# A change to a kernel

A Trainium2 kernel in Tile. Each change is traced through the code before it is run; then its result is given, and at the end why.

## The inputs

From the reference program:

~~~python
D_MODEL = 1024
BATCH = 1
SEQ = 512
DEPTH = 2
GRID_W = 64
CTX_LEN = 256
HEAD_DIM = 64
ATTN_W = D_MODEL // 2
N_Q_HEADS = ATTN_W // HEAD_DIM
N_KV_HEADS = max(1, N_Q_HEADS // 4)
GQA_GROUP = N_Q_HEADS // N_KV_HEADS
KV_W = N_KV_HEADS * HEAD_DIM
ROPE_AXIS_DIM = HEAD_DIM // 2
ROPE_THETA = 10000.0
Q_BLOCK = 128
FOURIER_W = D_MODEL // 4
FOURIER_GROUPS = 4
FOURIER_GROUP_DIM = FOURIER_W // FOURIER_GROUPS
HYENA_W = D_MODEL - ATTN_W - FOURIER_W
HYENA_BANDS = 16
HYENA_EMB = 1 + 2 * HYENA_BANDS
HYENA_FILTER_W = 64
HYENA_FAST_DECAY = 0.3
HYENA_SLOW_DECAY = 1.5
HYENA_TARGET = 1e-2
MIX_W = ATTN_W + FOURIER_W + HYENA_W
Q0 = 0
K0 = ATTN_W
V0 = K0 + KV_W
F0 = V0 + KV_W
H0 = F0 + FOURIER_W
IN_W = H0 + 3 * HYENA_W
D_FF = int(math.ceil(8 * D_MODEL / 3 / 128)) * 128
NORM_EPS = 1e-6
DEPTH_2 = 1
N_HEADS_DIL = D_MODEL // (2 * HEAD_DIM)
N_HEADS_NA = D_MODEL // (2 * HEAD_DIM)
WIDTH_DIL = N_HEADS_DIL * HEAD_DIM
WIDTH_NA = N_HEADS_NA * HEAD_DIM
NA_Q_ROWS = 4
def setup_inputs(seed=0):
    out = dict(first_inputs(seed))
    for name, value in second_inputs(seed + 1).items():
        if name != "x":
            out[name + "_2"] = value
    return out
def setup_inputs(seed=0):
    import zlib
    import numpy as np
    out = dict(_drawn_inputs(seed))
    spreads = {}
    factors = {'g_q': 8.0,
     'g_k': 8.0,
     'b_hy_conv': 7.871,
     'hy_b1': 2.955,
     'hy_fr1': 8.0,
     'hy_b2': 3.051,
     'hy_fr2': 8.0,
     'b_ffn_conv': 2.693,
     'g_out_dil_2': 3.976,
     'g_out_na_2': 4.962,
     'norm_ffn_g_2': 3.495,
     'b_group_2': 8.0,
     'b_router_2': 8.0,
     'norm_final_g_2': 2.915}
    for name, (base, spread) in spreads.items():
        noise = np.random.default_rng([zlib.crc32(name.encode()), seed]).standard_normal(out[name].shape)
        drawn = base * np.exp(spread * noise) if base else spread * noise
        out[name] = jnp.asarray(drawn.astype(out[name].dtype))
    for name, factor in factors.items():
        out[name] = (out[name] * factor).astype(out[name].dtype)
    return out
~~~

## The kernel

This version passes the check below. Parts that the changes do not touch are left out, as marked.

~~~python
import math
from collections import deque
from contextlib import contextmanager
import numpy as np
import concourse.bass as bass
import concourse.tile as tile
from concourse import mybir
F32 = mybir.dt.float32
F32R = mybir.dt.float32r
I32 = mybir.dt.int32
BF16 = mybir.dt.bfloat16
AF = mybir.ActivationFunctionType
ALU = mybir.AluOpType
AX = mybir.AxisListType
# ... lines 15 to 24 left out
    hi = np.ldexp(np.round(m * 4096.0) / 4096.0, e)
    r = v - hi
    m, e = np.frexp(r)
    lo = np.ldexp(np.round(m * 4096.0) / 4096.0, e)
# ... lines 29 to 43 left out
    hf, hi, tf = [], [], []
# ... lines 45 to 50 left out
    hf, hi = (np.stack(_split(np.stack(t, 1))).reshape(2, 128, 1024) for t in (hf, hi))
# ... lines 52 to 84 left out
    ac = ((tok % 64).astype(f)[:, None] * inv[None]).astype(np.float64)
# ... lines 86 to 126 left out
    I = {k: np.asarray(v) for k, v in I.items()}
# ... lines 128 to 189 left out
    for o, cb, k0, nk in ((0, 1, 0, 384), (384, 0, 0, 256), (640, 3, 256, 256)):
        k = k0 + np.arange(nk)
        kc, kr = k // 8, k % 8
# ... lines 193 to 201 left out
class FM:
    def __init__(s, K, nb, c=True, name="f"):
# ... lines 204 to 213 left out
    def xb(s, p, kb):
        return s.x[p][kb // 2][:, kb % 2]
    def cb(s, p, kb):
        return s.c[p][kb // s.cn][:, kb % s.cn]
# ... lines 218 to 225 left out
class Kern:
    def __init__(K, tc, A, off, out, dbg=None):
        K.tc, K.nc, K.A, K.off, K.out = tc, tc.nc, A, off, out
        K.dbg = dbg or {}
        K.n = 0
        K.bal = 0.0
        K.gate = None
        K.marks = []
    def pg(K, shape, dt, name):
        return K.pp.tile(shape, dt, tag="pg", name=name)
    def bank(K, shape, dt=F32, name="ps", tag="b"):
        return K.ps.tile(shape, dt, tag=tag, name=name, bufs=K.PS[tag])
    @contextmanager
    def psum(K, **tags):
        with K.tc.tile_pool(name="ps", bufs=1, space=PSUM, reuse_waits="tile") as K.ps:
            K.PS = tags
            yield
    def sm(K, shape, name, dt=F32, bufs=4):
        return K.sp.tile(shape, dt, tag=name, name=name, bufs=bufs)
    def t2(K, shape, name, dt=F32):
        return K.sq.tile(shape, dt, tag="t2", name=name, bufs=K.B_t2)
    def te(K, shape, name, dt=F32):
        return K.sq.tile(shape, dt, tag="te", name=name, bufs=K.B_te)
    def v(K, name, a=0, b=None):
        o, n = K.off[name]
        return K.cv[:, o + a:o + (n if b is None else b)]
    def phase(K, name):
        K.marks.append((name, K.nc.cur_bb.bb.instructions[-1].name))
# ... lines 254 to 260 left out
        K.lastmm = mm(out, st[1], mv[0], start=False, stop=stop)
    def wload(K, src, pg=None, off=None, pool=False):
# ... lines 263 to 268 left out
        if pg:
            hi, lo = pg([128, 1024], F32R, "whx"), pg([128, 1024], F32R, "wlx")
        else:
            hi = K.wp.tile([128, 1024], F32R, tag="whi", name="whi", bufs=K.NW)
            lo = K.wp.tile([128, 1024], F32R, tag="wlo", name="wlo", bufs=K.NW)
        nc.scalar.activation(hi, raw, AF.Copy)
        (nc.gpsimd if pool else nc.vector).tensor_tensor(lo, raw, hi.bitcast(F32), op=ALU.subtract)
# ... lines 276 to 279 left out
    def split(K, hi, lo, src, eng=None):
        nc = K.nc
        nc.scalar.activation(hi, src, AF.Copy)
        (eng or nc.vector).tensor_tensor(lo, src, hi.bitcast(F32), op=ALU.subtract)
    def rsqrt(K, v, n, mul, add, name="rs", bufs=4):
        nc = K.nc
        s = K.sm([128, n], name + "s", bufs=bufs)
        nc.vector.tensor_scalar(s, v, mul, add, op0=ALU.mult, op1=ALU.add)
# ... lines 288 to 290 left out
    def setup(K):
        nc, A = K.nc, K.A
        nv = A["cv"].shape[1]
        K.cv = K.cp.tile([128, nv], F32, name="cv")
        nc.sync.dma_start(K.cv, A["cv"])
        K.ident = K.cp.tile([128, 128], F32, name="ident")
        nc.sync.dma_start(K.ident, A["ident"])
        K.identr = K.cp.tile([128, 128], F32R, name="identr")
        nc.vector.tensor_copy(K.identr, K.ident)
        K.nf = 0
        K.sgn = K.cp.tile([128, 19], F32, name="sgn")
        nc.sync.dma_start(K.sgn, A["sgn"])
        K.alt = K.cp.tile([128, 4, 4], F32R, name="alt")
        nc.vector.tensor_copy(K.alt.rearrange("p a b -> p (a b)"), K.sgn[:, 0:16])
        K.hyrn = [[None, None], [None, None]]
        K.hyk = [[None, None], [None, None]]
        K.hyq = [[None, None], [None, None]]
        K.cs = K.cp.tile([128, 8, 32], F32, name="cs")
# ... lines 309 to 311 left out
        K.mhalf = K.cp.tile([128, 16], F32, name="mhalf")
        nc.vector.memset(K.mhalf, -0.5)
        K.md = [[K.dp.tile([2, 1024], F32, name=f"md{i}{g}") if g in (2, 5) else None for g in range(6)] for i in range(2)]
        K.mc = [[None if g in (2, 5) else K.cp.tile([128, 8, 2], F32, name=f"mc{i}{g}") for g in range(6)] for i in range(2)]
        K.xd = K.dp.tile([768, 1024], F32, name="xd")
    def setup3(K):
        K.rope = K.cp.tile([128, 2, 4, 64], F32, name="rope")
        K.nc.sync.dma_start(K.rope.rearrange("p a b c -> p (a b c)"), K.A["rope"])
    def xsrc(K, tb, first):
        if first:
# ... lines 322 to 327 stand in the diff
            for k in range(8):
                w = K.rm.tile([128, 1024], F32, tag="rawm", name="wm", bufs=K.NRM) if ahead else K.pg([128, 1024], F32, "wm")
                d = nc.sync.dma_start(w, A["wmod"][i, k * 128:k * 128 + 128, g * 1024:g * 1024 + 1024])
                if ahead:
                    K.gated(d, K.modmm0)
# ... lines 333 to 338 stand in the diff
            nc.vector.tensor_tensor(mr, ps, bm[:, 0], op=ALU.add)
            if g in (1, 4):
                nc.vector.scalar_tensor_tensor(mr, mr, 1.0, bm[:, 1], op0=ALU.add, op1=ALU.mult)
            elif g in (2, 5):
                nc.vector.tensor_tensor(mr, mr, bm[:, 1], op=ALU.mult)
            if g in (2, 5):
                for r in range(2):
                    for t in range(4):
                        nc.sync.dma_start(K.md[i][g][r:r + 1, t * 256:t * 256 + 256], mr[32 * t + r:32 * t + r + 1, :])
            else:
                pt = K.bank([128, 2, 128], name="mpt", tag=tag)
                for h in range(2):
# ... lines 351 to 356 stand in the diff
        return t
    def mrow(K, i, g, tb):
        r = 0 if tb < 4 else 1
        return K.row(K.md[i][g][r:r + 1, :], f"mod{g}")
    def sumsq(K, src, ss):
        junk = K.sp.tile([128, 1024], BF16, tag="junk", name="junk", bufs=1)
        K.nc.scalar.activation(junk, src, AF.Square, accum_out=ss)
    def to_h(K, xs, tb0, h, cols, dst=None):
        nc = K.nc
        ss = K.sm([128, 2], "ss")
        for j, x in enumerate(xs):
# ... lines 368 to 370 left out
        for j, x in enumerate(xs):
            t = dst[j] if dst else K.pg([128, 1024], F32, "xn")
            nc.vector.tensor_scalar(t, x, r[:, j:j + 1], None, op0=ALU.mult)
            xn.append(t)
# ... lines 375 to 377 left out
        for kp in range(4):
            ps = K.bank([128, 2, 256], name="tps", tag="T")
            for q in range(2):
# ... lines 381 to 383 left out
                if g == "x":
                    hi, lo = (h.x[p][kp][:, q, c0:c0 + 256] for p in range(2))
                else:
                    hi, lo = (h.c[p][kp // 2][:, k % 4, :] for p in range(2))
# ... lines 388 to 400 left out
    def gated(K, ins, gate=None):
        gate = gate or K.gate
        if gate is not None:
            K.tc.add_manual_dep(ins.ins, gate.ins.name,
                                mybir.DependencyInfo(mybir.DependencyClass.NoSync, mybir.DependencyReason.DATA), reason="gate")
        return ins
    def ldr(K, shape, name, src, pg=None):
# ... lines 408 to 419 left out
    def butterfly(K, X, sg, names, pg=None):
        A, B = X
        pg = pg or K.pg
        Va = pg([128, 2, 2, 256], F32, names + "a")
        Vb = pg([128, 2, 2, 256], F32, names + "b")
        add, sub = ALU.add, ALU.subtract
# ... lines 426 to 433 left out
    def sums(K, P, names, pg=None):
# ... lines 435 to 446 left out
        nc.vector.tensor_scalar(a, ps, b, fr, op0=ALU.add, op1=ALU.mult)
# ... lines 448 to 458 left out
        return K.wp.tile(shape, dt, tag="whi", name=name, bufs=K.NW)
    def wlo(K, shape, dt, name):
        return K.wp.tile(shape, dt, tag="wlo", name=name, bufs=K.NW)
# ... lines 462 to 502 left out
    def filter(K, i, g, h2, w3, dec, hf):
        nc = K.nc
        n = 256 if g else 512
        nb = n // 128
# ... lines 507 to 528 left out
        for b in range(nb):
# ... lines 530 to 532 left out
            rb = (nb - b) % nb
# ... lines 534 to 549 left out
        for cb in range(2):
# ... lines 551 to 554 left out
        K.hyrn[i][g] = rn
# ... lines 556 to 559 left out
        K.hyq[i][g] = e
        sc = float(nb) / (2 * n)
        for b in range(nb):
            rb = (nb - b) % nb
            op = ALU.add if b == 0 else ALU.subtract
            nc.vector.tensor_tensor(e[:, :, nb - 1 + b], al[:, :, 0, b], al[:, :, 1, rb], op=op)
        nc.vector.tensor_scalar(e[:, :, nb - 1:2 * nb - 1], e[:, :, nb - 1:2 * nb - 1], sc, None, op0=ALU.mult)
        nc.vector.tensor_scalar(e[:, :, 0:nb - 1], e[:, :, nb:2 * nb - 1], -1.0, None, op0=ALU.mult)
        if nb == 4:
            V = K.butterfly(K.sums(Fs, "ksum", K.whi), 1, "kv", K.whi)
        else:
            t = K.whi([128, 2, 2, 256], F32, "kva")
            nc.vector.tensor_tensor(t[:, 0], Fs[0], Fs[1], op=ALU.add)
            nc.vector.tensor_tensor(t[:, 1], Fs[0], Fs[1], op=ALU.subtract)
            V = [t]
        kd = K.dp.tile([len(V), 128, 1024], F32, name=f"hyk{i}{g}")
        K.hyk[i][g] = kd
        for j, t in enumerate(V):
            nc.sync.dma_start(kd[j], t.rearrange("p a b c -> p (a b c)"))
        yield
    def dwconv(K, dst, ps, w, n):
        nc = K.nc
        nc.scalar.activation(dst, ps, AF.Identity, scale=w[1], bias=w[3])
        nc.vector.scalar_tensor_tensor(dst[:, 1:n], ps[:, 0:n - 1], w[0], dst[:, 1:n], op0=ALU.mult, op1=ALU.add)
        nc.vector.scalar_tensor_tensor(dst[:, 0:n - 1], ps[:, 1:n], w[2], dst[:, 0:n - 1], op0=ALU.mult, op1=ALU.add)
    def fm_prod(K, h, w, g, tag="b"):
        n = 512 if g == "x" else 256
        ps = K.bank([128, n], name="fps", tag=tag)
# ... lines 588 to 594 stand in the diff
        q = K.qkv_tiles(i)
        T1 = K.t2([128, 2, 4, 64], "rt1")
        T2 = K.t2([128, 2, 4, 64], "rt2")
        for s, nm in enumerate((f"gq{i}", f"gk{i}")):
# ... lines 599 to 607 left out
        def run(n=1):
            for _ in range(n):
                if side:
                    side.popleft()()
# ... lines 612 to 617 stand in the diff
                    ps = K.bank([128, 512], name="qps", tag="q")
                    for k in range(8):
# ... lines 620 to 626 left out
        for tb in range(6):
            ps = K.bank([128, 256], name="kvps", tag="q")
            for k in range(8):
# ... lines 630 to 643 stand in the diff
                side.extend(K.k_steps(i, q, kr[1], 1, T1, T2))
        K.fd = K.dp.tile([6, 128, 1024], F32, name=f"fd{i}")
        for b in range(2):
            w = K.wk(K.wload(A["win"][i, 6 + b]), 128)
            for g in gs:
                n = 512 if g == "x" else 256
                ps = K.fm_prod(h, w, g)
                hi, lo = (K.te([128, 512], "fs", F32R)[:, :n] for p in range(2))
                K.split(hi, lo, ps)
                for p, t in enumerate((hi, lo)):
# ... lines 654 to 659 stand in the diff
        for b in (0, 1, 2, 4, 3, 5):
            w = K.wk(K.wload(A["win"][i, 8 + b]), 128)
            for g in gs:
# ... lines 663 to 670 left out
                else:
                    b2 = b - 4
# ... lines 673 to 679 stand in the diff
        zv = z.rearrange("p t h (a b c) -> p t h a b c", a=2, b=2)
        xv = x.rearrange("p t h (a b c) -> p t h a b c", a=2, b=2)
        tv = tv.rearrange("p t (a b c) -> p t a b c", a=2, b=2)
        T, H = shape
# ... lines 684 to 691 left out
    def q_steps(K, i, q, ps, tb, T1, T2):
# ... lines 693 to 698 left out
        def s1():
            nc.scalar.activation(x2.rearrange("p a b -> p (a b)"), ps, AF.Copy)
            nc.scalar.activation(y2.rearrange("p a b -> p (a b)"), ps, AF.Square)
            nc.vector.tensor_reduce(ss, y2, axis=AX.X, op=ALU.add)
# ... lines 703 to 712 left out
        def s3():
            c0 = (tb % 4) * 128
            for hq in range(2):
# ... lines 716 to 719 left out
                pt = K.bank([128, 4, 128], F32R, "qtp", tag="T")
# ... lines 721 to 728 left out
    def k_steps(K, i, q, x, c, T1, T2):
        nc = K.nc
        T = 2 if c else 4
# ... lines 732 to 750 left out
        def s3(tb):
            t = K.t2([128, 2, 2, 2, 64], "kt", F32R)
            yv = y[:, tb].unsqueeze(2).to_broadcast([128, 2, 2, 64])
            nc.scalar.activation(t[:, 0], yv, AF.Copy)
            nc.vector.tensor_tensor(t[:, 1], yv, t[:, 0].bitcast(F32), op=ALU.subtract)
            pt = K.bank([128, 4, 128], F32R, "ktp", tag="T")
            for a in range(2):
                for hh in range(2):
                    nc.tensor.transpose(pt[:, 2 * a + hh], t[:, a, hh].rearrange("p a b -> p (a b)"), K.identr)
            for a in range(2):
                dst = ((q.KHc, q.KLc) if c else (q.KHx, q.KLx))[a]
                K.ev(dst[:, :, tb * 128:tb * 128 + 128], pt[:, 2 * a:2 * a + 2].bitcast(F32))
        return [s1, s2] + [(lambda tb=tb: s3(tb)) for tb in range(T)]
    def qkv_tiles(K, i):
        class Q:
            pass
        q = Q()
        q.Qx = [K.pg([128, 2, 512], F32R, f"qs{b}") for b in range(4)]
        q.Qc = [K.pg([128, 4, 256], F32R, f"qsc{b}") for b in range(2)] if i == 0 else None
        q.KHx = K.pg([128, 2, 512], F32R, "khx")
# ... lines 771 to 781 stand in the diff
        return t.rearrange({3: "p a b -> p (a b)", 4: "p a b c -> p (a b c)", 5: "p a b c d -> p (a b c d)"}[len(t.shape)])
    def ev(K, dst, src):
        K.n += 1
        if K.n % 2:
            K.nc.scalar.activation(dst, src, AF.Copy)
        else:
            K.nc.vector.tensor_copy(dst, src)
    def attn_unit(K, q, main, extra, vmain, vextra, dst, f32=False):
        nc = K.nc
        parts = 2 if extra else 1
        mx = K.sm([128, 2, 2], "mx")
        E, sp = [], []
        for j in range(2):
            n, kh, kl, bias, _ = main[j]
            s = K.bank([128, 512], name="sps", tag="S")[:, :n]
            nc.tensor.matmul(s, q[j], kh, start=True, stop=False)
            nc.tensor.matmul(s, q[j], kl, start=False, stop=True)
            e = K.te([128, 512], "E")[:, :n]
            if bias is None:
                nc.vector.tensor_reduce(mx[:, 0, j:j + 1], s, axis=AX.X, op=ALU.max, negate=True)
            else:
                nc.vector.tensor_tensor_reduce(out=e, in0=s, in1=bias, scale=-1.0, scalar=1e38, op0=ALU.add, op1=ALU.min,
                                               accum_out=mx[:, 0, j:j + 1])
                s = e
            E.append(e)
            sp.append(s)
# ... lines 808 to 817 left out
        sm = K.sm([128, 2, 2], "smx")
        for j in range(2):
            nc.scalar.activation(E[j], sp[j], AF.Exp, bias=nm[:, j:j + 1], scale=1.0 if main[j][3] is None else -1.0,
                                 accum_out=sm[:, 0, j:j + 1])
# ... lines 822 to 825 left out
        rr = K.sm([128, 2], "rr")
        nc.vector.reciprocal(rr, sm[:, 0])
        nb = len(vmain)
        if f32:
# ... lines 830 to 832 left out
            po = K.bank([128, 128], name="po", tag="o")
            for j in range(2):
                p = K.pg([128, 6, 128], F32, "ptf")
                for t, e, n in ((p[:, 0:4], E[j], 4), (p[:, 4:6], ex[:, j], 2)):
                    pt = K.bank([128, 4, 128], name="ptp", tag="T")[:, :n]
# ... lines 838 to 844 left out
        hi = K.pg([128, 4, 256], F32R, "pth")
        lo = K.pg([128, 4, 256], F32R, "ptl")
        for j in range(2):
# ... lines 848 to 851 left out
            pt = K.bank([128, 4, 128], name="ptp", tag="T")
# ... lines 853 to 856 left out
        if extra:
            for j in range(2):
                nc.gpsimd.tensor_tensor(ex[:, j], ex[:, j], rr[:, j:j + 1].to_broadcast([128, 256]), op=ALU.mult)
            pt = K.bank([128, 2, 2, 128], name="ptx", tag="T")
# ... lines 861 to 864 left out
            v = pt.rearrange("p b j c -> p b (j c)")
            K.split(xl[:, 0], xl[:, 1], v)
        po = K.bank([128, 256], name="po", tag="o")
        mm = []
        for b in range(nb):
            js = [j for j in range(2) if main[j][4] <= b < main[j][4] + main[j][0] // 128]
            c = slice(js[0] * 128, js[-1] * 128 + 128)
            for t in (hi, lo):
                mm.append((po[:, c], vmain[b], t[:, b, c], len(js)))
        if extra:
            for b in range(2):
                for p in range(2):
                    mm.append((po, vextra[b], xl[:, p, b], 2))
        mm.sort(key=lambda t: -t[3])
        for j, (o, v, t, _) in enumerate(mm):
            K.mark = nc.tensor.matmul(o, v, t, start=(j == 0), stop=(j == len(mm) - 1))
        t = K.t2([64, 256], "pvl")
        nc.scalar.activation(t, po[64:128], AF.Copy)
        dst(po[0:64], t)
    @staticmethod
    def drive(main, side, n):
        for _ in main:
            for _ in range(n):
                next(side, None)
        for _ in side:
# ... lines 890 to 921 stand in the diff
        Fc = None if last else K.ldr([128, 2, 2, 256], "Fc", K.fd[2], pg)
        bd = K.ldr([128, 2, 2, 128], "bd", A["bd64"], pg)
        wf = t2([128, 2, 256], "wf")
        nc.sync.dma_start(wf.rearrange("p a b -> p (a b)"), A["wfour"][i])
        wr = pg([128, 2, 2, 256], F32R, "wr")
        K.split(wr[:, 0], wr[:, 1], wf)
        tf = [[K.ldr([128, 2, 384], f"tf{p}{j}", A["ftab"][2 * p + j], pg) for j in range(2)] for p in range(2)]
        W = pg([128, 2, 512], F32R, "Wh"), pg([128, 2, 512], F32R, "Wl")
        for b in range(2):
# ... lines 931 to 934 left out
            K.split(W[0][:, b], W[1][:, b], ps)
        yield
        for g in (["x"] if last else ["x", "c"]):
            nb = 4 if g == "x" else 2
            ab = []
            for r in range(nb):
# ... lines 941 to 946 left out
                K.split(tl[0][:, r % 2], tl[1][:, r % 2], ps)
                ab.append((tl[0][:, r % 2], tl[1][:, r % 2]))
                if r % 2:
                    yield
            for ob in range(2):
                P = {}
                for r0 in range(0, nb, 2):
                    ps = K.bank([128, 2, 256], name="yps")
                    for j in range(2):
                        r = r0 + j
                        cls = r * (4 // nb)
                        for s in range(2):
                            st = tuple(ab[r][z][:, s * 256 + ob * 128:s * 256 + ob * 128 + 128] for z in range(2))
                            c0 = 128 if s == 0 else 0
# ... lines 961 to 977 stand in the diff
                    m = 2.0 ** 0.5
                    y = y[:, 0:256]
                    e = t2([128, 128], "foe")
                    nc.scalar.activation(e, P[0][:, 0:128], AF.Copy, scale=m)
                    nc.vector.scalar_tensor_tensor(y[:, 0:128], P[1][:, 0:128], m, e, op0=ALU.mult, op1=ALU.add)
                    nc.vector.scalar_tensor_tensor(y[:, 128:256], P[1][:, 0:128], -m, e, op0=ALU.mult, op1=ALU.add)
                K.split(out.part(0, ob, g), out.part(1, ob, g), y)
                yield
    def hyena(K, i, out, last, pg, t2):
        nc, A = K.nc, K.A
        hf = [K.ldr([128, 4, 2, 128], f"hf{p}", A["hftab"][p], pg) for p in range(2)]
        hi = [K.ldr([128, 4, 2, 128], f"hi{p}", A["hitab"][p], pg) for p in range(2)]
        for gi, g in enumerate(["x"] if last else ["x", "c"]):
            if gi:
                t = pg([128, 2, 2, 256], F32, "x0uc")
                K.gated(nc.sync.dma_start(K.flat(t), K.fd[5]))
                x0, u = t[:, 0], t[:, 1]
            else:
                x0, u = pg([128, 2, 512], F32, "x0"), pg([128, 2, 512], F32, "u")
                K.gated(nc.sync.dma_start(K.flat(u), K.fd[4]))
                K.gated(nc.sync.dma_start(K.flat(x0), K.fd[3]))
# ... lines 999 to 1029 left out
            V = K.butterfly(Sm, 1, "uv", pg) if nb == 4 else Sm
# ... lines 1031 to 1094 left out
    def down(K, y, tbs, items, first, tag="b"):
        nc = K.nc
        n = len(items)
        for tb in tbs:
# ... lines 1099 to 1112 left out
    def xload(K, tbs, first):
        xs = {}
        for tb in tbs:
            xs[tb] = K.pg([128, 1024], F32, "xt")
            K.gated(K.nc.sync.dma_start(xs[tb], K.xsrc(tb, first)))
        return xs
    def pair(K, i, w, p, y, xs, h, G, cols, last=False):
        nc = K.nc
        tb = (2 * p, 2 * p + 1)
# ... lines 1122 to 1129 left out
        for j in range(2):
# ... lines 1131 to 1133 left out
            if last:
                K.dump(f"x{tb[j]}", x)
# ... lines 1136 to 1142 stand in the diff
        def taps(b):
            return [K.v(f"fc{i}{t}", b, b + 1) for t in (0, 1, 2, "b")]
        def flush(pend):
            items = []
            for act, j0 in pend:
                for b in range(2):
                    w = K.wload(A["wdown"][i, j0 + b])
                    items.append(((lambda tb, act=act, b=b: act.st(b, tb)), w))
# ... lines 1151 to 1153 left out
        for j in range(NFF):
            if j % 2 == 0:
                act = FM(K, 2, not last, "act")
            ws = [K.wk(K.wload(A["wup"][i, 2 * j + s]), 128) for s in range(2)]
            P = {}
            if j == 0:
                for g in gs:
                    for s in range(2):
                        P[g, s] = K.bank([128, 512 if g == "x" else 256], name="ups", tag="u")
                for p in range(2 if last else 3):
                    pair(p)
                    c = slice(p * 256, p * 256 + 256) if p < 2 else slice(0, 256)
                    g = "x" if p < 2 else "c"
# ... lines 1167 to 1173 stand in the diff
                for s in range(2):
                    ps = P[g, s] if j == 0 else K.fm_prod(h, ws[s], g, "u")
                    c = K.te([128, 512], "cvf")[:, :n]
                    K.dwconv(c, ps, taps(s * NFF + j), n)
                    t.append(c)
# ... lines 1179 to 1189 stand in the diff
    def cols(K, i, w, p):
        r = p // 2
        return K.mc[i][4 if w else 1][:, :, r], K.mc[i][3 if w else 0][:, :, r]
    def layer(K, i):
        nc, A = K.nc, K.A
        last = i == 1
        K.share = 0.5 if last else 0.3
        tbs = range(4) if last else range(6)
        y = {}
        m = {} if last else dict(m=1)
        tc = K.tc
# ... lines 1201 to 1207 stand in the diff
                    next(fil)
                    xs = {}
# ... lines 1210 to 1213 left out
                    K.mod(0, (1, 0), tag="q")
                    h = FM(K, 8, True, "h")
                    K.gate = K.modmm0 = K.modmm
                    for tb in range(2, 6):
                        K.gated(nc.sync.dma_start(xs[tb], K.xsrc(tb, True)))
                    K.setup3()
                    K.phase("filters0")
                    for _ in fil:
                        pass
                    def pair(p):
                        K.to_h([xs[2 * p], xs[2 * p + 1]], 2 * p, h, K.cols(0, 0, p), [xs[2 * p], xs[2 * p + 1]])
                else:
                    h = FM(K, 8, True, "h")
# ... lines 1227 to 1237 stand in the diff
                    def outA(tb, hf):
                        def f():
                            if hf == 0:
                                K.ya = K.wp.tile([128, 1024], F32, tag="raw", name="ya", bufs=K.NRAW)
                            c = slice(hf * 512, hf * 512 + 512)
                            ps = K.bank([128, 512], name="dps")
                            for k in range(4):
                                K.mm3(ps, mixA.st(k, tb), (ws[k][0][:, c], ws[k][1][:, c]), k == 0, k == 3)
                            K.ev(K.ya[:, c], ps)
# ... lines 1247 to 1249 left out
                    for n, _ in enumerate(K.attention(i, q, mixA, last)):
# ... lines 1251 to 1253 left out
                            side.extend([outA(n // 4, hf) for hf in range(2)])
                        if n == 15:
# ... lines 1256 to 1264 stand in the diff
                def fpg(shape, dt, name):
                    return fx.tile(shape, dt, tag="fx", name=name, bufs=12)
                def ft2(shape, name, dt=F32):
                    return fx.tile(shape, dt, tag="ft", name=name, bufs=4)
                def side():
# ... lines 1270 to 1282 stand in the diff
                    for tb in tbs:
                        y[tb] = K.pg([128, 1024], F32, f"y{tb}")
# ... lines 1285 to 1291 stand in the diff
                    ws = [K.wload(A["wout"][i, k]) for k in range(4)]
                    K.down(y, tbs, [((lambda tb, b=b: mixA.st(b, tb)), ws[b]) for b in range(4)], True)
                    K.gate = K.lastmm
                    K.outFH(i, y, tbs, mixF, mixH)
            with K.psum(u=4, T=3, **m):
                K.phase(f"ffn{i}")
                h2 = FM(K, 8, not last, "h2")
                K.y = {}
                def tail():
# ... lines 1301 to 1307 stand in the diff
        K.G = K.grows(i, 0, i == 1)
        K.down(y, tbs, [((lambda tb, b=b: (mixF if b < 2 else mixH).st(b % 2, tb)), ws[b]) for b in range(4)], False)
    def second(K, h):
        nc, A = K.nc, K.A
        y, xs, G = K.y, K.xs, K.G
        K.mf = [K.pg([128, 2, 512], F32, f"mf{b}") for b in range(4)]
        K.acc = [K.t2([128, 512], f"acc{b}") for b in range(2)]
        mix = FM(K, 8, False, "mix2")
        with K.psum(S=3, T=2, o=1, b=2):
            K.phase("win2")
            wv = [K.wk(K.wload(A["win2"][8 + j], K.px), 512) for j in range(4)]
            V = []
            for p in range(2):
                K.pair(1, 1, p, y, xs, h, G, (K.v("gm2"), None), True)
                for kb in (2 * p, 2 * p + 1):
# ... lines 1323 to 1325 left out
                    V.append(K.vsplit(ps))
# ... lines 1327 to 1329 left out
            T = {}
            for f in K.head_steps(0, h, T):
                f()
            for n in range(8):
                K.phase(f"head{n}")
                side = deque(K.head_steps(n + 1, h, T)) if n < 7 else deque()
                if n == 3:
                    vf = []
# ... lines 1338 to 1350 left out
                        def out(tb, half=half, ws=ws):
                            if half == 0:
                                xs[tb] = K.pg([128, 1024], F32, "x2")
                                nc.sync.dma_start(xs[tb], K.xd[tb * 128:tb * 128 + 128, :])
                            K.out2(xs[tb], mix, 2 * half, tb, ws, ro[:, tb:tb + 1])
# ... lines 1356 to 1361 left out
                if n == 3:
                    V = []
# ... lines 1364 to 1371 left out
        ps = K.bank([128, 4], name="oss")
        for tb in range(4):
# ... lines 1374 to 1383 left out
    def vsplit(K, ps):
        t = K.pg([128, 8, 2, 64], F32R, "v2")
        pv = ps.rearrange("p (h d) -> p h d", d=64)
# ... lines 1387 to 1396 left out
        ps = K.fm_prod(h, w, "x")
# ... lines 1398 to 1402 left out
    def mix_split(K, mix, b):
        f = K.mf[b // 2][:, b % 2]
        gain = K.v("gon" if b > 3 else "god", b % 4, b % 4 + 1)
        hi, lo = (mix.xb(p, b) for p in range(2))
        K.nc.scalar.activation(hi, f, AF.Copy, scale=gain)
        K.nc.vector.scalar_tensor_tensor(lo, f, gain, hi.bitcast(F32), op0=ALU.mult, op1=ALU.subtract)
    def head_steps(K, n, h, T):
        nc, A = K.nc, K.A
        br, hp = divmod(n, 4)
        T[n] = [None] * 4
        def qk(s):
# ... lines 1414 to 1416 left out
            lo = K.px([128, 2, 512], F32R, "s2l") if s else K.t2([128, 512], "qlo", F32R)
# ... lines 1418 to 1447 left out
        br, hp = divmod(n, 4)
        Q, KH, KL, bt = T
# ... lines 1450 to 1469 left out
                def dst(a, b, hh=hh):
                    r = slice(64 * hh, 64 * hh + 64)
                    nc.vector.tensor_tensor(tokv(fb[r]), locv(a), locv(b), op=ALU.add)
# ... lines 1473 to 1482 left out
    def second_tail(K, mix, xs):
# ... lines 1484 to 1489 left out
        K.eqm = K.rp.tile([128, 256], BF16, name="eqm")
        nc.scalar.activation(K.eqm, mo[:, 128:384], AF.Copy)
        lg = K.rp.tile([128, 4, 20], F32, name="rlg")
        G = K.row(A["grow"][1:2], "gfin")
        gf = K.row(A["grow"][0:1], "gf2")
        xnd = K.dp.tile([512, 1024], F32, name="xnd")
        K.yb = [K.dp.tile([n * 128 + 1, 1024], F32, name=f"yb{n}") for n in (17, 4)]
# ... lines 1497 to 1505 left out
        for tb in range(4):
# ... lines 1507 to 1512 left out
        K.wrow = wrow
        fin = K.order[-2:]
        S = K.pg([128, 2, 4, 128], F32R, "fS")
        T = {}
# ... lines 1517 to 1552 left out
        for tb in (2, 3):
            nc.gpsimd.tensor_tensor(xs[tb], xs[tb], ts[2 * tb][0], op=ALU.add)
        for tb in range(4):
# ... lines 1556 to 1569 left out
        for tb in range(4):
# ... lines 1571 to 1600 left out
        def sm(shape, name, dt=F32):
            return K.rp.tile([128] + shape, dt, name=name)
# ... lines 1603 to 1619 left out
        red(el, tmp, axis=AX.X, op=ALU.add)
# ... lines 1621 to 1654 left out
        g, hi = sm([64], "rg1"), sm([64], "rhi")
        ts(g, rk, 128.0, None, op0=ALU.is_ge)
        stt(hi, rk, 256.0, g, op0=ALU.is_ge, op1=ALU.add)
        stt(hi, rk, 384.0, hi, op0=ALU.is_ge, op1=ALU.add)
# ... lines 1659 to 1661 left out
        tt(g4, g4, d.unsqueeze(1).to_broadcast([128, 4, 16]), op=ALU.mult)
        tt(g4, g4, e16.unsqueeze(1).to_broadcast([128, 4, 16]), op=ALU.add)
        X = sm([2, 64], "rX")
        tt(X[:, 0], g, hi, op=ALU.add)
        stt(X[:, 1], hi, -128.0, rk, op0=ALU.mult, op1=ALU.add)
        P = sm([2, 2, 64], "rP")
        for c in range(2):
            tt(P[:, c], X, OH[:, c].unsqueeze(1).to_broadcast([128, 2, 64]), op=ALU.mult)
        S = sm([2, 2, 4], "rS")
# ... lines 1671 to 1686 left out
        tt(u, j7, pre.unsqueeze(1).to_broadcast([128, 7, 16]), op=ALU.is_ge)
        tt(w, j7, inc.unsqueeze(1).to_broadcast([128, 7, 16]), op=ALU.is_lt)
        tt(u, u, w, op=ALU.mult)
        tt(u, u, e16.unsqueeze(1).to_broadcast([128, 7, 16]), op=ALU.mult)
        ex = sm([7], "rex")
        red(ex, u, axis=AX.X, op=ALU.add)
        wrow = sm([7, 6], "rwr", I32)
        stt(wrow, ex.unsqueeze(2).to_broadcast([128, 7, 6]), 768.0, wc.rearrange("p (j c) -> p j c", c=6), op0=ALU.mult, op1=ALU.add)
        red(gw, ge, axis=AX.X, op=ALU.add)
# ... lines 1696 to 1745 left out
    def wconv(K, raw, pool, pg=False):
# ... lines 1747 to 1753 left out
        (nc.gpsimd if pool else nc.vector).tensor_tensor(lo, raw, hi.bitcast(F32), op=ALU.subtract)
# ... lines 1755 to 1763 left out
    def page(K, j, name, dt=F32):
        if j < 19:
            return K.pg([128, 1024], dt, name)
        return K.wp.tile([128, 1024], dt, tag="raw", name=name, bufs=K.NRAW)
# ... lines 1768 to 1871 left out
~~~

## The check

Each version is built for the chip and then run in the instruction-level simulator with its race detector on. The run must end, and the outputs must be finite and agree with the reference within bounds. A version can fail by a data race, a semaphore race, a deadlock, NaN or inf, wrong values, a read of memory that it has not written, or a refusal by the build. The simulator fills memory that was never written with NaN and refuses most reads of bytes that still belong to an earlier tile. Tile gives a tile its slot at its first write; tiles of one tag take their slots in the order in which the code first writes them, while other ready work may be reordered; a deadlock over slots is found when the kernel is built.

## Change 1, to the kernel above

~~~diff
--- before.py
+++ after.py
@@ -322,6 +322,9 @@
             return K.A["x"][tb * 128:tb * 128 + 128, :] if tb < 4 else K.A["ctx"][(tb - 4) * 128:(tb - 3) * 128, :]
         return K.xd[tb * 128:tb * 128 + 128, :]
     def mod(K, i, groups, ahead=False, tag="m"):
+        for _ in K.mod_steps(i, groups, ahead, tag):
+            pass
+    def mod_steps(K, i, groups, ahead=False, tag="m"):
         nc, A = K.nc, K.A
         for g in groups:
             ps = K.bank([128, 256], name="mps", tag=tag)
@@ -333,6 +336,8 @@
                 for t in range(4):
                     K.modmm = nc.tensor.matmul(ps[32 * t:32 * t + 32, :], K.cs[:, k, :], w[:, t * 256:t * 256 + 256],
                                      start=(k == 0), stop=(k == 7), tile_position=(0, 32 * t))
+                if k < 7:
+                    yield
             bm = K.sm([128, 2, 256], "bm", bufs=1)
             nc.sync.dma_start(bm.rearrange("p a b -> p (a b)"), A["bmod"][i, :, g])
             mr = K.sm([128, 256], "mr", bufs=1)
@@ -351,6 +356,7 @@
                     nc.tensor.transpose(pt[:, h], mr[:, h * 128:h * 128 + 128], K.ident)
                 nc.vector.tensor_copy(K.mc[i][g].rearrange("p (t h) r -> p h t r", h=2),
                                       pt.rearrange("p h (t c) -> p h t c", c=32)[:, :, :, 0:2])
+            yield
     def row(K, src, name):
         t = K.pg([128, 1024], F32, name)
         K.gated(K.nc.sync.dma_start(t, src.to_broadcast([128, 1024])))
@@ -588,7 +594,7 @@
         for k in range(8):
             K.mm3(ps, (w[0][:, k], w[1][:, k]), h.mv(k, g), k == 0, k == 7)
         return ps
-    def mixer_in(K, i, pair, h, last):
+    def mixer_in(K, i, pair, h, last, mods):
         nc, A = K.nc, K.A
         gs = ["x"] if last else ["x", "c"]
         tbs = range(4) if last else range(6)
@@ -612,6 +618,7 @@
         wq = [K.wk(K.wload(A["win"][i, j]), 512) for j in range(4)]
         for p in range(3):
             pair(p)
+            next(mods, None)
             run(4)
             for tb in (2 * p, 2 * p + 1):
                 if tb in tbs:
@@ -630,14 +637,10 @@
                 w = wkv[k // 4]
                 K.mm3(ps, h.st(k, tb), (w[0][:, k % 4], w[1][:, k % 4]), k == 0, k == 7)
             run()
+            for _ in range(2):
+                next(mods, None)
             nc.scalar.activation(kr[tb // 4][:, tb % 4].rearrange("p h d -> p (h d)"), ps[:, 0:128], AF.Copy)
-            V = q.V[0][:, tb] if tb < 4 else q.V[1][:, tb - 4]
-            pv = ps[:, 128:256].rearrange("p (h d) -> p h d", d=64)
-            if last:
-                nc.scalar.activation(V, pv, AF.Copy)
-            else:
-              nc.scalar.activation(V[:, :, 0], pv, AF.Copy)
-              nc.vector.tensor_tensor(V[:, :, 1], pv, V[:, :, 0].bitcast(F32), op=ALU.subtract)
+            nc.scalar.activation(q.V[:, tb].rearrange("p h d -> p (h d)"), ps[:, 128:256], AF.Copy)
             if tb == 3:
                 side.extend(K.k_steps(i, q, kr[0], 0, T1, T2))
             if tb == 5:
@@ -654,6 +657,7 @@
                     dst = K.fd[p, :, b * 512:b * 512 + 512] if g == "x" else K.fd[2, :, p * 512 + b * 256:p * 512 + b * 256 + 256]
                     nc.sync.dma_start(dst, t.bitcast(F32))
                 run(2)
+                next(mods, None)
         def taps(b):
             return [K.v(f"hc{i}{t}", b, b + 1) for t in (0, 1, 2, "b")]
         hy = {}
@@ -673,7 +677,10 @@
                     nc.gpsimd.tensor_tensor(t, hy[g], t, op=ALU.mult)
                     nc.sync.dma_start(K.fd[4, :, b2 * 512:b2 * 512 + 512] if g == "x" else K.fd[5, :, 512 + b2 * 256:768 + b2 * 256], t)
                 run(2)
+                next(mods, None)
         run(100)
+        for _ in mods:
+            pass
         K.gate = K.lastmm
         return q
     def rot(K, z, x, tv, shape):
@@ -771,11 +778,7 @@
         q.KLx = K.pg([128, 2, 512], F32R, "klx")
         q.kc = K.pg([128, 2, 2, 256], F32R, "khlc")
         q.KHc, q.KLc = q.kc[:, 0], q.kc[:, 1]
-        if i == 0:
-            q.V = [K.pg([128, 4, 2, 2, 64], F32R, "vx"), K.pg([128, 2, 2, 2, 64], F32R, "vc")]
-        else:
-            t = K.pg([128, 6, 2, 64], F32, "vf")
-            q.V = [t[:, 0:4], t[:, 4:6]]
+        q.V = K.pg([128, 6, 2, 64], F32, "vf")
         return q
     @staticmethod
     def flat(t):
@@ -890,32 +893,64 @@
             pass
     def attention(K, i, q, mixA, last):
         nc = K.nc
-        V = [[[t[:, b, kvh] if last else t[:, b, kvh].rearrange("p a b -> p (a b)") for b in range(n)] for t, n in zip(q.V, (4, 2))]
-             for kvh in range(2)]
-        def out(hi, lo):
-            def dst(a, b):
-                if b is None:
-                    K.split(hi, lo, a)
-                    return
-                f = K.t2([128, 128], "pvf")
-                for hh in range(2):
-                    c = slice(hh * 128, hh * 128 + 128)
-                    nc.vector.tensor_tensor(f[64 * hh:64 * hh + 64], a[:, c], b[:, c], op=ALU.add)
-                K.split(hi, lo, f)
-            return dst
         for qb in range(4 if last else 6):
+            c = slice(qb % 4 * 128, qb % 4 * 128 + 128)
             for hp in range(4):
                 kvh = hp // 2
-                vst, vsc = V[kvh]
-                kc = (q.KHc[:, kvh], q.KLc[:, kvh])
-                c = slice(qb % 4 * 128, qb % 4 * 128 + 128)
+                V = [q.V[:, b, kvh] for b in range(6)]
                 if qb < 4:
-                    K.attn_unit([q.Qx[hp][:, hh, c] for hh in range(2)], [(512, q.KHx[:, kvh], q.KLx[:, kvh], None, 0)] * 2, [kc] * 2,
-                                vst, vsc, out(mixA.xb(0, hp)[:, c], mixA.xb(1, hp)[:, c]), last)
+                    Q = [q.Qx[hp][:, hh, c] for hh in range(2)]
+                    out = mixA.xb(0, hp)[:, c], mixA.xb(1, hp)[:, c]
                 else:
-                    K.attn_unit([q.Qc[hp // 2][:, (2 * hp) % 4 + hh, c] for hh in range(2)], [(256, kc[0], kc[1], None, 0)] * 2, None,
-                                vsc, None, out(mixA.cb(0, hp)[:, c], mixA.cb(1, hp)[:, c]))
+                    Q = [q.Qc[hp // 2][:, (2 * hp) % 4 + hh, c] for hh in range(2)]
+                    out = mixA.cb(0, hp)[:, c], mixA.cb(1, hp)[:, c]
+                K.attn_pair(Q, (q.KHx[:, kvh], q.KLx[:, kvh]) if qb < 4 else None, (q.KHc[:, kvh], q.KLc[:, kvh]), V, *out)
                 yield
+    def attn_pair(K, q, kx, kc, V, hi, lo):
+        nc = K.nc
+        nx = 4 if kx else 0
+        n = 128 * (nx + 2)
+        mx, sm, rr = K.sm([128, 2], "mx"), K.sm([128, 2], "smx"), K.sm([128, 2], "rr")
+        E, S = [], None
+        for j in range(2):
+            if kx or not j:
+                S = K.bank([128, 1024], name="sps", tag="S")
+            o = 0 if kx else 512 * j
+            for p in range(2):
+                if kx:
+                    nc.tensor.matmul(S[:, 0:512], q[j], kx[p], start=p == 0, stop=p == 1)
+            for p in range(2):
+                nc.tensor.matmul(S[:, o + n - 256:o + n], q[j], kc[p], start=p == 0, stop=p == 1)
+            s = S[:, o:o + n]
+            nc.vector.tensor_reduce(mx[:, j:j + 1], s, axis=AX.X, op=ALU.max, negate=True)
+            e = K.pg([128, 768], F32, "E")[:, 0:n]
+            nc.scalar.activation(e, s, AF.Exp, bias=mx[:, j:j + 1], accum_out=sm[:, j:j + 1])
+            E.append(e)
+        nc.vector.reciprocal(rr, sm)
+        blocks = [(j, b) for b0, b1 in (((0, 4), (4, 6)) if kx else ((0, 2),)) for j in range(2) for b in range(b0, b1)]
+        P = {}
+        page = K.pg([128, 8, 128], F32, "pt") if kx else None
+        for g in range(0, len(blocks), 4):
+            pt = K.bank([128, 4, 128], name="ptp", tag="T")
+            t = page[:, g:g + 4] if kx and g < 8 else K.t2([128, 4, 128], "pt2")
+            for m, (j, b) in enumerate(blocks[g:g + 4]):
+                nc.tensor.transpose(pt[:, m], E[j][:, b * 128:b * 128 + 128], K.ident)
+                P[j, b] = t[:, m]
+            K.ev(t, pt)
+        ob = K.bank([128, 2, 128], name="po", tag="o")
+        for j in range(2):
+            r = slice(64 * j, 64 * j + 64)
+            d = nc.tensor.matmul(ob[r, 1], rr[:, j:j + 1].to_broadcast([128, 64]), K.ident, start=True, stop=True, tile_position=(0, 64 * j))
+        nb = nx + 2
+        for b in range(nb):
+            for j in range(2):
+                K.mark = nc.tensor.matmul(ob[64 * j:64 * j + 64, 0], V[b + 4 - nx], P[j, b], start=b == 0, stop=b == nb - 1, tile_position=(0, 64 * j))
+                K.gated(K.mark, d)
+        rb = K.t2([128, 128], "rb")
+        nc.scalar.activation(rb, ob[:, 1], AF.Copy)
+        f = K.t2([128, 128], "pvf")
+        nc.vector.tensor_tensor(f, ob[:, 0], rb, op=ALU.mult)
+        K.split(hi, lo, f)
     def fourier(K, i, out, last, pg, t2):
         nc, A = K.nc, K.A
         Fx = [K.ldr([128, 2, 512], f"Fx{p}", K.fd[p], pg) for p in range(2)]
@@ -961,17 +996,18 @@
                             mv = tuple(tf[z][cls // 2][:, cls % 2, c0:c0 + 256] for z in range(2))
                             K.mm3(ps[:, j], st, mv, s == 0, s == 1)
                         P[r] = ps[:, j]
+                    if g == "x" and r0 == 0:
+                        e = t2([128, 2, 256], "foe")
+                        nc.scalar.activation(e[:, 0, 0:128], P[0][:, 0:128], AF.Copy)
+                        nc.scalar.activation(e[:, 1], P[1], AF.Copy)
                     yield
                 y = t2([128, 512], "foy")
                 if g == "x":
-                    e = t2([128, 2, 256], "foe")
-                    nc.scalar.activation(e[:, 0, 0:128], P[2][:, 0:128], AF.Copy)
-                    nc.scalar.activation(e[:, 1], P[3], AF.Copy)
                     ac = t2([128, 2, 256], "foac")
-                    nc.vector.tensor_tensor(ac[:, 0, 0:128], P[0][:, 0:128], e[:, 0, 0:128], op=ALU.add)
-                    nc.vector.tensor_tensor(ac[:, 0, 128:256], P[0][:, 0:128], e[:, 0, 0:128], op=ALU.subtract)
-                    nc.vector.tensor_tensor(ac[:, 1, 0:128], P[1][:, 0:128], e[:, 1, 0:128], op=ALU.add)
-                    nc.vector.tensor_tensor(ac[:, 1, 128:256], P[1][:, 128:256], e[:, 1, 128:256], op=ALU.subtract)
+                    nc.vector.tensor_tensor(ac[:, 0, 0:128], e[:, 0, 0:128], P[2][:, 0:128], op=ALU.add)
+                    nc.vector.tensor_tensor(ac[:, 0, 128:256], e[:, 0, 0:128], P[2][:, 0:128], op=ALU.subtract)
+                    nc.vector.tensor_tensor(ac[:, 1, 0:128], e[:, 1, 0:128], P[3][:, 0:128], op=ALU.add)
+                    nc.vector.tensor_tensor(ac[:, 1, 128:256], e[:, 1, 128:256], P[3][:, 128:256], op=ALU.subtract)
                     nc.gpsimd.tensor_tensor(y[:, 0:256], ac[:, 0], ac[:, 1], op=ALU.add)
                     nc.vector.tensor_tensor(y[:, 256:512], ac[:, 0], ac[:, 1], op=ALU.subtract)
                 else:
@@ -1136,7 +1172,7 @@
         K.to_h([xs[t] for t in tb], tb[0], h, cols, ys)
     def grows(K, i, w, last):
         return [K.mrow(i, 5 if w else 2, tb) for tb in ((0,) if last else (0, 4))]
-    def ffn(K, i, pair, h, y, last, tail, filler):
+    def ffn(K, i, pair, h, y, last, tail, mods):
         nc, A = K.nc, K.A
         gs = ["x"] if last else ["x", "c"]
         tbs = range(4) if last else range(6)
@@ -1167,7 +1203,6 @@
                     for s in range(2):
                         for k in range(8):
                             K.mm3(P[g, s][:, c], (ws[s][0][:, k], ws[s][1][:, k]), tuple(t[:, c] for t in h.mv(k, g)), k == 0, k == 7)
-                filler()
             for g in gs:
                 n = 512 if g == "x" else 256
                 t = []
@@ -1179,11 +1214,15 @@
                 nc.scalar.activation(t[0], t[0], AF.Silu)
                 nc.gpsimd.tensor_tensor(t[1], t[0], t[1], op=ALU.mult)
                 K.split(act.part(0, j % 2, g), act.part(1, j % 2, g), t[1])
+            for _ in range(3):
+                next(mods, None)
             if j % 2 == 1:
                 if pend and j < NFF - 1:
                     flush(pend)
                     pend = []
                 pend.append((act, j - 1))
+        for _ in mods:
+            pass
         K.gate = K.lastmm
         tail()
         flush(pend)
@@ -1201,7 +1240,7 @@
         def wpool():
             return tc.tile_pool(name="wp", bufs=1)
         with wpool() as K.wp:
-            with K.psum(T=3 - last, q=2, b=3):
+            with K.psum(T=2, q=2, b=3 + last, **m):
                 if i == 0:
                     K.phase("start")
                     fil = K.filters()
@@ -1227,11 +1266,11 @@
                     def pair(p):
                         K.pair(0, 1, p, K.y, K.xs, h, K.G, K.cols(1, 0, p))
                 K.phase(f"win{i}")
-                q = K.mixer_in(i, pair, h, last)
+                q = K.mixer_in(i, pair, h, last, iter(()) if last else K.mod_steps(0, (2, 3, 4, 5), True))
             mixA = FM(K, 4, not last, "mixA")
             if i == 0:
                 yd = K.dp.tile([6, 128, 1024], F32, name="yd")
-                with K.psum(S=3, T=2, o=1, m=1, b=1):
+                with K.psum(S=2, T=2, o=1, b=1):
                     K.phase(f"att{i}")
                     ws = [K.wload(A["wout"][i, k]) for k in range(4)]
                     side = deque()
@@ -1256,9 +1295,6 @@
                             K.gate = K.mark
                     while side:
                         side.popleft()()
-                    K.phase("mod0b")
-                    K.mod(0, (2, 3, 4, 5), True)
-                    K.mod(1, (1, 0), True)
         mixF, mixH = FM(K, 2, not last, "mixF"), FM(K, 2, not last, "mixH")
         if i == 1:
             with tc.tile_pool(name="fx", bufs=1) as fx:
@@ -1270,13 +1306,13 @@
                     yield from K.fourier(i, mixF, last, fpg, ft2)
                     K.phase(f"hy{i}")
                     yield from K.hyena(i, mixH, last, fpg, ft2)
-                with K.psum(S=3, T=2, o=1, b=2):
+                with K.psum(S=2, T=2, o=1, b=1):
                     K.phase(f"att{i}")
                     K.drive(K.attention(i, q, mixA, last), side(), 2)
                     K.gate = K.mark
         with wpool() as K.wp:
             if i == 0:
-                with K.psum(b=7, m=1):
+                with K.psum(b=8):
                     K.phase(f"hy{i}")
                     K.drive(K.fourier(i, mixF, last, K.pg, K.t2), K.hyena(i, mixH, last, K.pg, K.t2), 1)
                     K.gate = K.lastmm
@@ -1285,7 +1321,6 @@
                         nc.sync.dma_start(y[tb], yd[tb])
                     K.phase(f"wout{i}")
                     K.outFH(i, y, tbs, mixF, mixH)
-                    K.mod(1, (2, 3), True)
             else:
                 with K.psum(b=8):
                     K.phase(f"wout{i}")
@@ -1301,7 +1336,7 @@
                     K.xs = K.xload(tbs, False)
                     K.G = K.grows(i, 1, last)
                 K.ffn(i, lambda p: K.pair(i, 0, p, y, K.xs, h2, K.G, K.cols(i, 1, p)), h2, K.y, last, tail,
-                      lambda: None if last else K.mod(1, (4, 5), True))
+                      iter(()) if last else K.mod_steps(1, range(6), True))
     def outFH(K, i, y, tbs, mixF, mixH):
         ws = [K.wload(K.A["wout"][i, k]) for k in range(4, 8)]
         K.xs = K.xload(tbs, i == 0)
~~~

### Trace

1. The hunks, in order.
- `mod` becomes a drain of the new generator `mod_steps`, which yields after matmul rounds k = 0..6 and once at the end of each group. In the `ahead` calls it touches tags "m", "rawm", "bm" and "mr".
- `mixer_in` takes `mods` and calls `next(mods, None)` in four loops, then drains it. V becomes one F32 tile `q.V`.
- `qkv_tiles`: one page `[128, 6, 2, 64]` replaces two pages for i == 0.
- `attention` now calls `attn_pair`, with `S` tiles of `[128, 1024]`, "E" and "pt" pages, and one "po" bank.
- `fourier`: `e` now copies P[0] and P[1], earlier than before.
- `ffn`: `filler` becomes `mods`, three steps per j.
- `layer`: four PSUM pools are recounted, and three `K.mod` calls are removed.

2. PSUM sums, at 8 banks of 2 KiB per partition.
- Mixer, i = 0: `T=2, q=2, b=3 + last, **m` gives 2+2+3+1 = 8. For i = 1 `m` is empty: 2+2+4 = 8.
- Attention: `S` is 1024 x 4 = 4096 bytes, two banks each. S=2 gives 4, plus T=2, o=1, b=1, total 8.
- The layer 0 hyena pool is `b=8`; ffn is 4+3+1 = 8 for i = 0.
Every pool fits. The tags that code requests must also exist: `mod_steps` in mixer 0 and ffn 0 asks for "m", and both pools have it. The start phase uses tag "q". No `K.mod` remains in the attention or `b=8` pools.

3. `mod_steps`: is a group's bank disturbed across yields?
- Bank "m" has one buffer. `ps` is written over k = 0..7 and read by `tensor_tensor(mr, ps, ...)`; only then is `pt` first written, for groups 0, 1, 3 and 4. The next group's `ps` follows the copy of `pt` into `K.mc`. First writes therefore go ps, pt, ps for those groups and ps, ps after groups 2 and 5, and each predecessor's readers come earlier in the code.
- Nothing else in these pools is shown using "m", so the `start` of an interleaved matmul acts on a different bank. The Trainium skill (PSUM) confines the clearing to one bank and the written quadrants.
- The rounds place four column tiles at 32t, as before.
Closed.

4. Are all modulation groups written before their reads?
- Each group takes 8 steps. Mixer 0 has groups 2, 3, 4 and 5, 32 steps. The calls are 3 (pair) + 12 (six tb by two) + 4 (b by g) + 12 (six b by two g) = 31, and `for _ in mods: pass` finishes the rest.
- ffn 0 has `range(6)`, 48 steps. NFF from D_FF = 2816 is 22 if it counts blocks of 128, giving 66 calls, and a drain follows in any case.
- Readers: `K.cols(0, 1, p)` reads `mc[0][4]` and `mc[0][3]` in ffn 0, after mixer 0. `mrow` for layer 0 reads `md[0][2]` and `md[0][5]` later still. Layer 1 reads all of `mc[1]` and `md[1]` after ffn 0. The groups removed, (1,0), (2,3) and (4,5) of i = 1, are exactly `range(6)`.
- `K.modmm0` is assigned in `K.gate = K.modmm0 = K.modmm` before `mixer_in`, so the gate of `ahead` DMAs exists. `K.rm` was used in attention 0 inside the same `with wpool()`, and again in ffn 0 after that pool closed. The lines after `mixer_in` up to the old use show no opening of it, so it is alive earlier.
Closed.

5. `q.V`: who writes and who reads?
- The write is `q.V[:, tb].rearrange("p h d -> p (h d)")` from `ps[:, 128:256]`: tb = 0..5, 128 elements each. The shape is 6 x 128 = 768 floats, 3072 bytes in a page that already holds 4096.
- The reader is `V[b + 4 - nx]`. For x, nx = 4 and b = 0..5 reads blocks 0..5. For ctx, nx = 0 and b = 0, 1 reads blocks 4 and 5.
All are written in `mixer_in`.

6. Scores in `attn_pair`.
- x, j = 0: a new S; `S[:, 0:512]` fills bank 0 in two matmuls, and `S[:, 512:768]` fills part of bank 1 in two. Each output stays within one bank. j = 1 takes the second S.
- ctx: one S; j = 0 writes 0:256 and j = 1 writes 512:768, in separate banks, so the second `start` does not touch the first.
- For x, the reduce and the Exp read 768 columns over two banks, and every column is written. The Trainium skill (advanced details) says one instruction may read several PSUM banks.
- `negate=True` gives -max as the bias, and the maximum spans x and ctx, which is the joint softmax.

7. Transposes.
- x blocks: (0,0..3), (1,0..3), then (0,4), (0,5), (1,4), (1,5), so 12 in three groups. g = 0 and 4 go into `page[:, 0:4]` and `page[:, 4:8]`; g = 8 goes into "pt2".
- ctx has one group in "pt2".
- `pt` is F32 like E and `K.ident`, so the transpose dtypes agree. Each bank is full before `K.ev`.

8. The "po" bank holds two groups. Does a `start` destroy one?
- `d` writes `ob[r, 1]`: broadcast rr transposed times identity, so column n becomes rr[n] on 64 rows, as needed. The operands are F32 SBUF and the output partition 64j matches `tile_position=(0, 64 * j)`.
- Then `start=b == 0` on `ob[.., 0]` clears the bits of its two quadrants, including the finished d columns. The skill's PSUM page says only bits are cleared, and nothing adds to those columns again.
- The dangerous order is a `d` issued after b = 0, because its clear would make b = 1 overwrite. `K.gated(K.mark, d)` holds every V matmul behind the j = 1 `d`. The j = 0 `d` is not named by that edge, but it is earlier in code and becomes ready on the same `reciprocal`, so nothing lets the j = 1 one overtake it.
- j = 0 and j = 1 are column tiles on disjoint quadrants, which may share a bank; neither uses another row tile.

9. Collision on "po": `activation(rb, ob[:, 1])` needs only the d columns, so could ACT read while PE writes column block 0? It comes after all the matmuls in code, and Tile's bank-level dependence within a tensor serializes the engines. The multiply waits for `rb`, so ACT and DVE do not meet there. The multiply has one PSUM input. f rows 0:64 and 64:128 are the two heads, as before.

10. Slots. Each unit takes two "E" pages and one "pt" page, first written in that order; E dies at its transposes and pt at its V matmuls. Attention 0 has Qx 4 + Qc 2 + khx, klx, kc and vf = 10 q pages, plus mixA. The mixer before it holds the larger `h` beside q. "pt2" dies before "pvf" is written. No waiting circle appears, though the pool's buffer count is left out.

11. `fourier` with b = 1 in layer 1.
- r0 = 0 fills a bank, and `e` takes P[0][:, 0:128] and all of P[1] at once, so the bank is free before r0 = 2. After that only P[2] and P[3] are read from PSUM.
- Signs: e0 + P2, e0 - P2, e1 + P3 on 0:128, and e1 - P3 on 128:256, matching the old P0, P1 minus P2, P3.
- `e` now lives across one yield. In layer 1 `side` runs fourier and then hyena, and "ft" has 4 slots for e, ac and y. In layer 0 hyena interleaves on K.t2, whose count is left out.

12. Hyena under `b=1`, and the layer 0 filters under T = 2, rest on omitted lines. Layer 1 already ran its mixer with T = 2. No printed line shows hyena holding two "b" banks.

13. The riskiest new access is the shared "po" bank, closed by `K.gated(K.mark, d)` and bank-level ordering. What remains is a possible slot deadlock in the unseen hyena lines. The printed lines show no fault, so the forecast is that it passes.

Verdict before the run: it passes the check (chance of passing: 75 in 100).

### Result

The version passed the check. It also gave the right result on a Trainium2 chip.

## Why change 1 passed

A near version deadlocked:

~~~text
DeadlockException: Deadlock detected!
Tile sps_10946 (needed by I-10947, InstMatmult from kernel.py::921) is waiting for a slot of tag 'S' of pool 'ps' (bufs=2); all of that tag's slots are held by sps_10859, sps_10867.
Tile u_11026 (needed by I-11027, InstDMACopy from kernel.py::1032) is waiting for a slot of tag 'fx' of pool 'fx' (bufs=12); all of that tag's slots are held by ab0_10655, ab0_10736, ab1_10656, ab1_10737, hf0_11017, hf1_11019, hi0_11021, hi1_11023, tf00_10627, tf01_10629, tf10_10631, tf11_10633.
Tile yps_10830 (needed by I-10831, InstMatmult from kernel.py::259) is waiting for a slot of tag 'b' of pool 'ps' (bufs=1); all of that tag's slots are held by yps_10756.
[cut]
~~~

From that version to this one:

~~~diff
--- before.py
+++ after.py
@@ -997,15 +997,16 @@
                             K.mm3(ps[:, j], st, mv, s == 0, s == 1)
                         P[r] = ps[:, j]
+                    if g == "x" and r0 == 0:
+                        e = t2([128, 2, 256], "foe")
+                        nc.scalar.activation(e[:, 0, 0:128], P[0][:, 0:128], AF.Copy)
+                        nc.scalar.activation(e[:, 1], P[1], AF.Copy)
                     yield
                 y = t2([128, 512], "foy")
                 if g == "x":
-                    e = t2([128, 2, 256], "foe")
-                    nc.scalar.activation(e[:, 0, 0:128], P[2][:, 0:128], AF.Copy)
-                    nc.scalar.activation(e[:, 1], P[3], AF.Copy)
                     ac = t2([128, 2, 256], "foac")
-                    nc.vector.tensor_tensor(ac[:, 0, 0:128], P[0][:, 0:128], e[:, 0, 0:128], op=ALU.add)
-                    nc.vector.tensor_tensor(ac[:, 0, 128:256], P[0][:, 0:128], e[:, 0, 0:128], op=ALU.subtract)
-                    nc.vector.tensor_tensor(ac[:, 1, 0:128], P[1][:, 0:128], e[:, 1, 0:128], op=ALU.add)
-                    nc.vector.tensor_tensor(ac[:, 1, 128:256], P[1][:, 128:256], e[:, 1, 128:256], op=ALU.subtract)
+                    nc.vector.tensor_tensor(ac[:, 0, 0:128], e[:, 0, 0:128], P[2][:, 0:128], op=ALU.add)
+                    nc.vector.tensor_tensor(ac[:, 0, 128:256], e[:, 0, 0:128], P[2][:, 0:128], op=ALU.subtract)
+                    nc.vector.tensor_tensor(ac[:, 1, 0:128], e[:, 1, 0:128], P[3][:, 0:128], op=ALU.add)
+                    nc.vector.tensor_tensor(ac[:, 1, 128:256], e[:, 1, 128:256], P[3][:, 128:256], op=ALU.subtract)
                     nc.gpsimd.tensor_tensor(y[:, 0:256], ac[:, 0], ac[:, 1], op=ALU.add)
                     nc.vector.tensor_tensor(y[:, 256:512], ac[:, 0], ac[:, 1], op=ALU.subtract)
~~~

The change cuts layer 1's attention pool to `K.psum(S=2, T=2, o=1, b=1)`. Its `side` generator runs `fourier`, which takes a "b" bank for `r0 == 0` and another for `r0 == 2`. One slot suffices only if every read of the first bank comes before the second bank's first write. The block under `if g == "x" and r0 == 0:` ensures this. It copies `P[0][:, 0:128]` and all of `P[1]` into `e` before the yield; afterwards only `P[2]` and `P[3]` are read from PSUM.

The near version copied `P[2]` and `P[3]` into `e`, and read `P[0]` and `P[1]` in the `ac` lines after that. The first bank could be freed only once the second had been written. The message names this pair: `yps_10830` waits for tag 'b' with `bufs=1`, held by `yps_10756`.

The other two waits likely follow. `u_11026` finds all 12 "fx" slots taken, among them four `ab` tiles that `fourier` still needs; `sps_10946` probably waits behind work stuck on the stalled bank.

The rule, from the code and the message: with one slot, a tile's last reader must not depend on the next tile of that tag. The old pool's `b=2` held both banks.

The trace in hindsight. The forecast was right. Step 11 decided it: the bank is free before `r0 = 2`.

Step 10 is false at "one "pt" page" for each unit: `page` is made only `if kx`, so a ctx unit takes none. Step 11 is false at "lives across one yield": `e` is made before the yield of `r0 = 0` and read after that of `r0 = 2`, so it spans two. Step 1 miscounts at "three `K.mod` calls are removed": with the one in the old `filler` lambda, `layer` loses four. Step 4 is false at "later still" for `md[0][2]`: `outFH` reads it through `K.grows(i, 0, i == 1)` before ffn 0, though still after mixer 0, so its conclusion stands.

Step 8's claim that "nothing lets the j = 1 one overtake it" rested on a guess about scheduling; the gate names only the last `d`. Steps 10 and 12 rested on omitted page counts and hyena lines. The pass settles the slot doubts of 10, 11 and 12; the separate chip result supports the shared "po" bank as scheduled.

To carry over. When a change cuts a PSUM tag to one slot, check for each pair of successive tiles of that tag that every read of the first can finish before the second is first written; copying the first out to SBUF beforehand achieves this.
